# A change to a kernel

A Trainium2 kernel in raw Bass. Each change is traced through the code before it is run; then its result is given, and at the end why.

## The inputs

From the reference program:

~~~python
D_MODEL = 1024
BATCH = 1
SEQ = 512
DEPTH = 2
MEM_LEN = 256
EPS = 1e-6
ROPE_THETA = 500000.0
Q_BLOCK = 128
DIFF_HEADS = 8
DIFF_HEAD_DIM = 64
DIFF_V_DIM = 2 * DIFF_HEAD_DIM
DIFF_ROT_DIM = DIFF_HEAD_DIM // 4
DIFF_QK_WIDTH = DIFF_HEADS * 2 * DIFF_HEAD_DIM
DIFF_V_WIDTH = DIFF_HEADS * DIFF_V_DIM
DIFF_LAMBDA_STD = 0.1
MLA_HEADS = 8
MLA_Q_LORA = 512
MLA_KV_LORA = 256
MLA_NOPE_DIM = 64
MLA_ROPE_DIM = 32
MLA_V_DIM = 64
MLA_QK_DIM = MLA_NOPE_DIM + MLA_ROPE_DIM
MLA_V_WIDTH = MLA_HEADS * MLA_V_DIM
CROSS_HEADS = 4
CROSS_HEAD_DIM = 128
CROSS_WIDTH = CROSS_HEADS * CROSS_HEAD_DIM
N_BRANCHES = 3
FFN_HIDDEN = -(-8 * D_MODEL // (3 * 256)) * 256
IN_SIZES = (DIFF_QK_WIDTH, DIFF_QK_WIDTH, DIFF_V_WIDTH, MLA_Q_LORA, MLA_KV_LORA, MLA_ROPE_DIM, CROSS_WIDTH, N_BRANCHES * D_MODEL)
IN_COLS = sum(IN_SIZES)
IN_SPLIT_POINTS = tuple(sum(IN_SIZES[:j + 1]) for j in range(len(IN_SIZES) - 1))
kernel_name = "hybrid_diffattn_mla_memxattn_gated_trunk"
def setup_inputs(seed: int = 0) -> dict:
    key = jax.random.key(seed)
    ks = iter(jax.random.split(key, 32))
    def w(shape):
        return jax.random.normal(next(ks), shape, jnp.float32) * (shape[-2] ** -0.5)
    def gain(shape):
        return 1.0 + 0.02 * jax.random.normal(next(ks), shape, jnp.float32)
    x = jax.random.normal(next(ks), (BATCH, SEQ, D_MODEL), jnp.float32)
    mem = jax.random.normal(next(ks), (BATCH, MEM_LEN, D_MODEL), jnp.float32)
    offsets = jax.random.randint(next(ks), (BATCH, 1), 0, 1024, dtype=jnp.int32)
    positions = offsets + jnp.arange(SEQ, dtype=jnp.int32)[None, :]
    return {
        "x": x,
        "mem": mem,
        "positions": positions,
        "attn_norm_w": gain((DEPTH, D_MODEL)),
        "w_in": w((DEPTH, D_MODEL, IN_COLS)),
        "diff_lambda": DIFF_LAMBDA_STD * jax.random.normal(next(ks), (DEPTH, 4, DIFF_HEAD_DIM), jnp.float32),
        "diff_subln_w": gain((DEPTH, DIFF_V_DIM)),
        "w_o_diff": w((DEPTH, DIFF_V_WIDTH, D_MODEL)),
        "mla_q_norm_w": gain((DEPTH, MLA_Q_LORA)),
        "mla_w_uq": w((DEPTH, MLA_Q_LORA, MLA_HEADS * MLA_QK_DIM)),
        "mla_kv_norm_w": gain((DEPTH, MLA_KV_LORA)),
        "mla_w_ukv": w((DEPTH, MLA_KV_LORA, MLA_HEADS * (MLA_NOPE_DIM + MLA_V_DIM))),
        "w_o_mla": w((DEPTH, MLA_V_WIDTH, D_MODEL)),
        "mem_norm_w": gain((DEPTH, D_MODEL)),
        "w_mem_kv": w((DEPTH, D_MODEL, 2 * CROSS_WIDTH)),
        "w_o_cross": w((DEPTH, CROSS_WIDTH, D_MODEL)),
        "w_out": w((DEPTH, D_MODEL, D_MODEL)),
        "ffn_norm_w": gain((DEPTH, D_MODEL)),
        "w_gate_up": w((DEPTH, D_MODEL, 2 * FFN_HIDDEN)),
        "w_down": w((DEPTH, FFN_HIDDEN, D_MODEL)),
        "final_norm_w": gain((D_MODEL,)),
    }
def setup_inputs(seed=0):
    import zlib
    import numpy as np
    out = dict(_drawn_inputs(seed))
    spreads = {}
    factors = {'attn_norm_w': 2.793,
     'diff_subln_w': 4.478,
     'mla_q_norm_w': 8.0,
     'mla_kv_norm_w': 8.0,
     'mem_norm_w': 8.0,
     'ffn_norm_w': 2.901,
     'final_norm_w': 2.949}
    for name, (base, spread) in spreads.items():
        noise = np.random.default_rng([zlib.crc32(name.encode()), seed]).standard_normal(out[name].shape)
        drawn = base * np.exp(spread * noise) if base else spread * noise
        out[name] = __import__('jax').numpy.asarray(drawn.astype(out[name].dtype))
    for name, factor in factors.items():
        out[name] = (out[name] * factor).astype(out[name].dtype)
    return out
~~~

## The kernel

This version passes the check below. Parts that the changes do not touch are left out, as marked.

~~~python
import math
from contextlib import ExitStack
import numpy as np
import concourse.bass as bass
from concourse import mybir
F32 = mybir.dt.float32
F32R = mybir.dt.float32r
BF16 = mybir.dt.bfloat16
I32 = mybir.dt.int32
ACT = mybir.ActivationFunctionType
ALU = mybir.AluOpType
AX = mybir.AxisListType
P = 128
D = 1024
SEQ = 512
MEM = 256
DEPTH = 2
# ... lines 18 to 20 left out
NT = SEQ // P
NM = MEM // P
HEADS = 8
CROSS = 4
ROT_D, ROT_M = 16, 32
Q_LORA, KV_LORA = 512, 256
# ... lines 27 to 30 left out
HALF = SEQ // 2
KV_ROWS = ((0, 3), (3, 3), (6, 2))
DIFF_SCALE = 64 ** -0.5
MLA_SCALE = 96 ** -0.5
CROSS_SCALE = 128 ** -0.5
C_CKV, C_XQ = 3584, 3872
# ... lines 37 to 43 stand in the diff
GATES_N, GATES_A, GATES_Z, GATES_B, GATES_L = 0, 1, 4, 5, 19
NOPE, ROPE_M, V_M = 64, 32, 64
CAUSAL = NT * (NT + 1) // 2 * P
G_ATTN, G_FFN, G_MEM, G_Q, G_KV, G_SUB, G_LAM, G_N = 0, 8, 16, 24, 28, 30, 31, 32
GAIN_COLS = DEPTH * G_N + KD
def q_off(t):
    return P * t * (t + 1) // 2
def k_off(j):
    return P * (NT * j - j * (j - 1) // 2)
class Tally:
    def __init__(self, sem, by, before=1, **stages):
        self.sem, self.by, self.start, total = sem, by, {}, 0
        for name, (per, steps) in stages.items():
            self.start[name] = (total, per)
            total += per * steps
        self.total, self.before = total, before
    def at(self, layer, stage, step=0, k=0):
        base, per = self.start[stage]
        return layer * self.total + step * per + (self.before + base + k)
    def index(self, layer, stage, step=0, k=0):
        base, per = self.start[stage]
        return layer * self.total + step * per + (base + k)
    def end(self, layers):
        return self.before + layers * self.total
def build_trunk(nc, x, mem, x_rows, mem_rows, positions, w_in, w_ckv, diff_lambda, w_o_diff, mla_w_uq, mla_w_ukv, w_o_mla, w_mem_kv,
                w_o_cross, w_out, w_gate_up, w_down, gain_cols, out, table_scratch, x_scratch, gate_scratch, rstd_scratch):
    ctx = ExitStack()
    with ctx:
        def sem(name):
            return ctx.enter_context(nc.semaphore(name))
# ... lines 74 to 76 left out
        def here(name, shape, dt=F32):
            t = nc.alloc_sbuf_tensor_at(name, shape, dt, offset=cursor[0])
            size = int(np.prod(shape[1:])) * (2 if dt == BF16 else 4)
            cursor[0] += (size + 31) // 32 * 32
            return t
        x_at = cursor[0]
        xT = here("xT", [P, KD, SEQ])
        def over_x(name, n, dt=F32R):
# ... lines 85 to 91 stand in the diff
        h_lo = here("h_lo", [P, KD, SEQ], F32R)
        raw = [here(f"raw{s}", [P, KD * P]) for s in range(2)]
        w_hi = [here(f"w_hi{s}", [P, KD * P], F32R) for s in range(4)]
        w_lo = [here(f"w_lo{s}", [P, KD * P], F32R) for s in range(4)]
        tables_d = here("tables_d", [P, 2, SEQ])
# ... lines 97 to 108 left out
        ident = here("ident", [P, P])
        mask = here("mask", [P, 2, P])
        ones = here("ones", [P, P])
        ones_r = here("ones_r", [P, P], F32R)
# ... lines 113 to 120 stand in the diff
        pool_mark = here("pool_mark", [P, 4])
        rstd_m = here("rstd_m", [P, MEM])
        assert cursor[0] <= nc.sbuf_usable_end, (cursor[0], nc.sbuf_usable_end)
        def at(name, offset, shape, dt=F32):
            return nc.alloc_sbuf_tensor_at(name, shape, dt, offset=base + offset)
        KB = 1024
# ... lines 127 to 139 left out
        ckv_lo = at("ckv_lo", 52 * KB, [P, KVT, SEQ], F32R)
# ... lines 141 to 146 stand in the diff
        v_lo = at("v_lo", T + 22 * KB, [P, NT, P], F32R)
# ... lines 148 to 150 left out
        mqT = at("mqT", T + 32 * KB, [P, SEQ])
        mkT = at("mkT", T + 34 * KB, [P, SEQ])
# ... lines 153 to 196 left out
        score = [bank("score0"), bank("score1"), bank("score2")]
# ... lines 198 to 203 left out
        SLOTS = dict(N=(5, 1), C=(4, CROSS - 1), A=(6, 1), Z=(9, 1), B=(5, HEADS - 1), L=(5, 1), E=(8, 2), F=(4, 2), G=(4, FT // 2), H=(8, 4))
        slot_hi = Tally(sem("slot_hi"), "act", **SLOTS)
        assert sum(per * steps for per, steps in SLOTS.values()) % 4 == 0
        slot_lo = Tally(sem("slot_lo"), "pool", 2, **SLOTS)
        slot_done = Tally(sem("slot_done"), "pe", **SLOTS)
        tile_done = Tally(sem("tile_done"), "pe", Z=(9, 1))
        uq_copied = Tally(sem("uq_copied"), "act", Z=(4, 1))
        k_nope_copied = Tally(sem("k_nope_copied"), "act", Z=(4, 1))
        mv_high = Tally(sem("mv_high"), "act", Z=(4, 1))
        mv_split = Tally(sem("mv_split"), "ve", Z=(4, 1))
        mq_copied = Tally(sem("mq_copied"), "act", B=(1, HEADS))
# ... lines 215 to 221 stand in the diff
        FLIPS = dict(C=(4, CROSS), B=(7, HEADS))
# ... lines 223 to 225 left out
        ATT = dict(C=(1, CROSS), B=(2, HEADS))
        att_full = Tally(sem("att_full"), "pe", **ATT)
        att_read = Tally(sem("att_read"), "ve", **ATT)
        kv_copied = Tally(sem("kv_copied"), "ve", C=(2, CROSS))
        xq_copied = Tally(sem("xq_copied"), "ve", C=(1, CROSS))
# ... lines 231 to 247 left out
        SQ = dict(C=(1, CROSS), F=(4, 2), H=(2, 4))
        sum_high = Tally(sem("sum_high"), "act", A=(1, 1), N2=(1, 1))
        sum_split = Tally(sem("sum_split"), "ve", A=(1, 1), N2=(1, 1))
        tile_ready = Tally(sem("tile_ready"), "ve", **SQ)
        sq_done = Tally(sem("sq_done"), "act", **SQ)
        sq_added = Tally(sem("sq_added"), "ve", 2, **SQ)
# ... lines 254 to 259 left out
        kv_rooted = Tally(sem("kv_rooted"), "act", A=(2, 1))
# ... lines 261 to 268 stand in the diff
        NORM = dict(A=(QT + KVT, 1), F=(4, 2), H=(2, 4))
# ... lines 270 to 305 left out
        y_scaled = [sem("y_scaled0"), sem("y_scaled1")]
        vec_step = Tally(sem("vec_step"), "ve", N1=(4, 1), C=(2, CROSS), A=(1, 1), P=(14, 1), B=(13, HEADS - 1), L=(7, 1),
                         E=(4, 2), N2=(4, 1), G=(2, FT // 2))
        tallies = [
            sq_done, sq_added, sum_high, sum_split, slot_hi, slot_done, tile_done, uq_copied, k_nope_copied, mv_high, mv_split, mq_copied, low_copied, om_done, score_full, bias_ready,
            exp_done, prob_ready, flip_full, flip_hi, flip_read, att_full, att_read, kv_copied,
            mla_ready, diff_ready, qk_hi, qk_split, x_stored, x_loaded, mem_loaded, xq_copied, v_copied, gate_copied, *gate_stored, gate_n_stored,
            *gate_loaded, gate_scaled, ssq_full, ssq_read, rms_ready, tile_ready, rstd_done, rstd_stored, rstd_loaded, kv_done,
            kv_squared, kv_meaned, kv_rooted, kv_ready, kv_flipped, a_squared, inv_ready, p_scaled, a_added, a_high, a_split, pair_ready, pair_hi, pair_lo, gl_ready, memh_hi, memh_lo,
# ... lines 315 to 318 left out
        def ring(stage, s, e=0):
            first, per = slot_done.start[stage]
            return (first + e * per + s) % 4
        def of_head(n, k):
            return ("Z", 0, (8, 0, 7)[k]) if n == 0 else ("B", n - 1, (0, 1, 3)[k])
        V, Q, K = range(3)
        def flip_of(h, k):
# ... lines 326 to 331 stand in the diff
# ... lines 332 to 336 left out
        def _(sp):
# ... lines 338 to 462 left out
            def low(s):
                for c in range(0, KD * P, 2 * P):
                    cols = slice(c, c + 2 * P)
                    ins = g.tensor_tensor(w_lo[s][:, cols], raw[s % 2][:, cols], w_hi[s][:, cols].bitcast(F32), ALU.subtract)
                ins.then_inc(slot_lo.sem, 1)
# ... lines 468 to 477 left out
        def _(pe):
# ... lines 479 to 528 left out
            def split_sum(split, read, hi, lo):
                pe.wait_ge(sum_split.sem, split)
                pe.wait_ge(ssq_read.sem, read)
                mm(ssq[:, :], ones_r[:, :], hi[:, :], start=True, stop=False)
                mm(ssq[:, :], ones_r[:, :], lo[:, :], start=False, stop=True).then_inc(ssq_full.sem, 1)
# ... lines 534 to 551 stand in the diff
                if part == 0:
                    pe.wait_ge(prob_ready.sem, prob_ready.at(l, "B", h, n + 1))
                fills = ((0,), (1,)) if part == 0 else ((2, 3),)
                for f, js in enumerate(fills):
# ... lines 556 to 563 left out
                pe.wait_ge(flip_read.sem, flip_read.at(l, "B", h, 7))
                pe.wait_ge(att_read.sem, att_read.at(l, "B", h, 1))
                product([(att[:, j * P:SEQ], v_hi[:, j, :], v_lo[:, j, :], pt_hi[:, k_off(j):k_off(j) + SEQ - j * P],
                          pt_lo[:, k_off(j):k_off(j) + SEQ - j * P]) for j in range(NT)]).then_inc(att_full.sem, 1)
            def latent_attend(l, h):
                pe.wait_ge(flip_read.sem, flip_read.at(l, "B", h, 4))
                pe.wait_ge(att_read.sem, att_read.at(l, "B", h))
                for j in range(NT):
                    cols = slice(k_off(j), k_off(j) + SEQ - j * P)
# ... lines 573 to 576 left out
                pe.wait_ge(v_copied.sem, v_copied.at(l, "B", h, 1))
# ... lines 578 to 595 left out
            def latent_keys(l, banks):
                width = KV_LORA + ROPE_M
                pe.wait_ge(exp_done.sem, exp_done.at(l, "B", 0))
                pe.wait_ge(flip_read.sem, flip_read.at(l, "B", 0))
                for s, (k0, n) in enumerate(KV_ROWS):
                    w = ring("A", 3 + s)
                    pe.wait_ge(slot_lo.sem, slot_lo.at(l, "A", 0, 4 + s))
                    for t, b in enumerate(banks):
                        c = slice(t * P, (t + 1) * P)
                        for k in range(n):
                            o, m, first = b[:, 0:width], slice(k * width, (k + 1) * width), k0 + k == 0
# ... lines 607 to 619 left out
            def value_tiles(l, s, banks):
                w = ring("Z", s)
                pe.wait_ge(slot_lo.sem, slot_lo.at(l, "Z", 0, s + 1))
                for t, b in enumerate(banks):
                    pe.wait_ge(k_nope_copied.sem, k_nope_copied.at(l, "Z", 0, t + 1))
                    c = slice(t * P, (t + 1) * P)
                    product([(b[:, :], ckv_hi[:, k, c], ckv_lo[:, k, c], w_hi[w][:, 512 * k:512 * k + 512], w_lo[w][:, 512 * k:512 * k + 512])
                             for k in range(KVT)]).then_inc((tile_done if t < 3 else slot_done).sem, 1)
            def head_squares(l, h):
                pe.wait_ge(a_split.sem, a_split.at(l, "B", h, 1))
                mm(proj[1][:, :], ones_r[:, :], sq_hi[:, :], start=True, stop=True).then_inc(ssq_full.sem, 1)
# ... lines 631 to 637 stand in the diff
                    return ring("B", s, h)
                unit(l, "B", h, 0, 0, (gate_copied, gate_copied.at(l, "B", h)) if h else (diff_ready, diff_ready.at(l, "B", 0, 2)),
                     KD, h_rhs, w=w(0)).then_inc(slot_done.sem, 1)
                if h:
# ... lines 642 to 653 stand in the diff
                causal_flip(l, h, 1, 0)
                unit(l, "B", h, 4, 0, (gate_copied, gate_copied.at(l, "B", h, 1)), 4, h_rhs, stop=False, w=w(4))
                causal_flip(l, h, 1, 1)
                unit(l, "B", h, 4, 0, None, 4, lambda k: h_rhs(k + 4), first=4 * P, start=False, w=w(4)).then_inc(slot_done.sem, 1)
# ... lines 658 to 660 left out
            def last_head(l, h):
                def gate(i, b, free):
                    unit(l, "L", 0, i, b, free, KD, h_rhs).then_inc(slot_done.sem, 1)
                gate(0, 0, (gate_copied, gate_copied.at(l, "L")))
# ... lines 665 to 675 stand in the diff
                causal_flip(l, h, 1, 0)
                unit(l, "L", 0, 4, 0, (gate_copied, gate_copied.at(l, "L", 0, 3)), 4, h_rhs, stop=False)
                causal_flip(l, h, 1, 1)
                unit(l, "L", 0, 4, 0, None, 4, lambda k: h_rhs(k + 4), first=4 * P, start=False).then_inc(slot_done.sem, 1)
                causal_attend(l, h)
                pe.wait_ge(exp_done.sem, exp_done.at(l, "B", h + 1))
# ... lines 682 to 698 left out
                pe.wait_ge(kv_copied.sem, kv_copied.at(l, "C", i, 1))
                pe.wait_ge(xq_copied.sem, xq_copied.at(l, "C", i, 1))
                pe.wait_ge(exp_done.sem, exp_done.at(l, "C", i))
# ... lines 702 to 706 left out
                pe.wait_ge(prob_ready.sem, prob_ready.at(l, "C", i, 1))
# ... lines 708 to 713 left out
                pe.wait_ge(flip_read.sem, flip_read.at(l, "C", i, 4))
                pe.wait_ge(att_read.sem, att_read.at(l, "C", i))
# ... lines 716 to 718 left out
                pe.wait_ge(kv_copied.sem, kv_copied.at(l, "C", i, 2))
# ... lines 720 to 723 left out
                unit(l, "C", i, 0, 0, (kv_copied, kv_copied.at(l, "C", i + 1)), KD, h_rhs).then_inc(slot_done.sem, 1)
# ... lines 725 to 729 left out
                unit(l, "C", i, 3, 1, (kv_copied, kv_copied.at(l, "C", i + 1, 1)), KD, h_rhs).then_inc(slot_done.sem, 1)
# ... lines 731 to 763 left out
                pe.wait_ge(sq_added.sem, sq_added.at(l, "C"))
# ... lines 765 to 784 left out
                    project_mem(l, "C", i, 1, 1, (tile_ready, tile_ready.at(l, "C", i + 1)))
# ... lines 786 to 795 left out
                    pe.wait_ge(flip_read.sem, flip_read.at(l, "C", i, 2))
# ... lines 797 to 813 left out
                query_tiles(l, 3, (proj[1], att), ((diff_ready, diff_ready.at(l, "B", 0, 1)), (mla_ready, mla_ready.at(l, "Z", 0, 2))))
# ... lines 815 to 819 left out
                pe.wait_ge(ssq_read.sem, ssq_read.at(l, "B", 0))
# ... lines 821 to 849 left out
                                pe.wait_ge(ssq_read.sem, ssq_read.at(l, "B", HEADS))
# ... lines 851 to 931 left out
        def _(act):
            sc = nc.scalar
# ... lines 934 to 958 left out
            def exps(l, stage, step, n, k, p, scale):
                _, bias, total, _ = stat[k]
                act.wait_ge(bias_ready.sem, bias_ready.at(l, stage, step, n + 1))
                for t in range(NT):
                    if stage == "C":
                        src, dst = score[t // 2][:, (t % 2) * MEM:(t % 2 + 1) * MEM], p[:, t * MEM:(t + 1) * MEM]
                    else:
                        b, c = {3: (0, 0), 2: (1, 0), 0: (1, 384), 1: (2, 0)}[t]
# ... lines 967 to 972 stand in the diff
            def causal_high(l, h, n, part):
                k = 1 + 3 * n
                if part == 0:
                    act.wait_ge(att_full.sem, att_full.at(l, "B", h, n))
# ... lines 977 to 981 left out
                act.wait_ge(att_full.sem, att_full.at(l, "B", h))
# ... lines 983 to 1004 left out
            def squares(l, stage, step, k, src):
                act.wait_ge(tile_ready.sem, tile_ready.at(l, stage, step, k + 1))
                act.wait_ge(sq_added.sem, sq_added.at(l, stage, step, k))
                scale = (Q_LORA if stage == "C" else D) ** -0.5
# ... lines 1009 to 1021 left out
                act.wait_ge(diff_ready.sem, diff_ready.at(l, "B", h, 1))
                copy(q1[0:64, :], mid[0:64, :]).then_inc(qk_hi.sem, 1)
                copy(q2[64:P, :], mid[64:P, :]).then_inc(qk_hi.sem, 1)
            def key_high(l, h):
                act.wait_ge(diff_ready.sem, diff_ready.at(l, "B", h, 2))
                copy(k1[0:64, :], mid[0:64, :]).then_inc(qk_hi.sem, 1)
                copy(k2[64:P, :], mid[64:P, :]).then_inc(qk_hi.sem, 1)
                copy(k1[64:P, :], mid[0:64, :]).then_inc(qk_hi.sem, 1)
                copy(k2[0:64, :], mid[64:P, :]).then_inc(qk_hi.sem, 1)
            def outs_high(l, k):
                copy(outs_hi[:, k, :], outs[:, k, :]).then_inc(outs_split_hi.sem, 1)
            def att_mla(l, h):
                act.wait_ge(att_full.sem, att_full.at(l, "B", h, 1))
                copy(att_low[0:V_M, :], att[V_M:2 * V_M, :]).then_inc(low_copied.sem, 1)
            def att_square(l, h):
                act.wait_ge(att_full.sem, att_full.at(l, "B", h, 2))
                act.wait_ge(ssq_full.sem, ssq_full.at(l, "B", h))
# ... lines 1039 to 1049 stand in the diff
                copy(sq_hi[0:64, :], a_sq[0:64, :]).then_inc(a_high.sem, 1)
            def head(l, h):
                n = h + 1
                exps(l, "B", h, 0, "m", p_a, MLA_SCALE)
                split_ahead(l, "B", h, 0, h)
                if h:
                    rms(l, "B", h - 1, 0, proj[1])
# ... lines 1057 to 1072 stand in the diff
                att_mla(l, h)
# ... lines 1074 to 1083 left out
            def last_head(l, h):
                exps(l, "B", h, 0, "m", p_a, MLA_SCALE)
                split_ahead(l, "L", 0, 0)
                rms(l, "B", h - 1, 0, proj[1])
                copy_gate(l, "L", 0, 0, 0, 0)
# ... lines 1089 to 1106 stand in the diff
                    act.wait_ge(gate_stored[b].sem, gate_stored[b].at(l, "L"))
                act.wait_ge(gate_n_stored.sem, gate_n_stored.at(l, "N", 0, 16))
                act.wait_ge(mla_ready.sem, mla_ready.at(l, "B", h, 1))
                act.wait_ge(mq_copied.sem, mq_copied.at(l, "B", h, 1))
                for e in range(2):
                    load_gates(l, 0, e)
                store_gate(l, "L", 0, 2, GATES_L + 2)
# ... lines 1114 to 1120 stand in the diff
                causal_high(l, h, 1, 1)
                outs_high(l, SPLIT[11])
                act.wait_ge(att_read.sem, att_read.at(l, "B", h, 1))
                outs_high(l, SPLIT[12])
# ... lines 1125 to 1133 left out
                exps(l, "C", i, 0, "m", p_a, CROSS_SCALE)
            def cross_high(l, i):
                act.wait_ge(att_full.sem, att_full.at(l, "C", i))
# ... lines 1137 to 1139 left out
                act.wait_ge(att_full.sem, att_full.at(l, "C", i))
# ... lines 1141 to 1195 left out
                    act.wait_ge(tile_ready.sem, tile_ready.at(l, "C"))
# ... lines 1197 to 1298 left out
                act.wait_ge(att_read.sem, att_read.at(l, "B", HEADS))
# ... lines 1300 to 1370 left out
            for half in range(2):
                cols, pair_t, t = slice(half * HALF, (half + 1) * HALF), slice(2 * half, 2 * half + 2), 2 * half + 1
# ... lines 1373 to 1386 left out
        def _(ve):
# ... lines 1388 to 1395 left out
            def chain(ins):
                state["n"] += 1
                ins.then_inc(vec_step.sem, 1)
                ve.wait_ge(vec_step.sem, state["origin"] + state["n"])
# ... lines 1400 to 1403 left out
            def rope(dst, src, rows, cos, sin, mask, last):
                ve.wait_ge(last[0].sem, last[1])
# ... lines 1406 to 1408 left out
                return v.tensor_tensor(dst[rows, :], mid[rows, :], rot[rows, :], ALU.add)
            def query_low(l, h):
                for k, (q, hi, lo) in enumerate(((q1, slice(0, 64), slice(64, P)), (q2, slice(64, P), slice(0, 64)))):
                    ve.wait_ge(qk_hi.sem, qk_hi.at(l, "B", h, k + 1))
# ... lines 1413 to 1419 stand in the diff
                    ins = v.tensor_tensor(k_lo[rows, :], mid[rows, :], k[rows, :].bitcast(F32), ALU.subtract)
                ins.then_inc(qk_split.sem, 1)
            def maxima(l, stage, step, n, k, scale):
                top, bias, _, _ = stat[k]
                if stage == "B":
                    for b, (c, tiles) in enumerate(((3 * P, 1), (2 * P, 2), (P, 1))):
                        ve.wait_ge(score_full.sem, score_full.at(l, stage, step, 3 * n + b + 1))
                        s = score[b][:, c:c + tiles * P]
                        ins = v.tensor_tensor(s, s, mask[:, 0:tiles, :].rearrange("p a n -> p (a n)"), ALU.add)
                    chain(ins)
                for t in (range(NT) if stage == "C" else (3, 2, 0, 1)):
                    if stage == "C":
                        src = score[t // 2][:, (t % 2) * MEM:(t % 2 + 1) * MEM]
                    else:
                        b, c = {3: (0, 0), 2: (1, 0), 0: (1, 384), 1: (2, 0)}[t]
                        src = score[b][:, c:c + (t + 1) * P]
                    if stage == "C" and t % 2 == 0:
                        ve.wait_ge(score_full.sem, score_full.at(l, stage, step, t // 2 + 1))
# ... lines 1438 to 1450 stand in the diff
                    ins = v.tensor_scalar(s, s, inv[:, t:t + 1], None, ALU.mult)
                return ins
            def flip_low(l, stage, step, k, dst, src, hi):
                ve.wait_ge(flip_hi.sem, flip_hi.at(l, stage, step, k + 1))
                v.tensor_tensor(dst, src, hi.bitcast(F32), ALU.subtract).then_inc(flip_read.sem, 1)
# ... lines 1456 to 1486 left out
                ve.wait_ge(low_copied.sem, low_copied.at(l, "B", h, 1))
                v.tensor_tensor(outs[half_of(h), 8 + h // 2, :], att[0:V_M, :], att_low[0:V_M, :], ALU.add).then_inc(att_read.sem, 1)
            def out_qk(l, h, which, b, last=None):
                stage, step, s = of_head(h, which)
                ve.wait_ge(slot_done.sem, slot_done.at(l, stage, step, s + 1))
                last = last or (qk_split, qk_split.at(l, "B", h, 1 if which == K else 0))
# ... lines 1493 to 1501 left out
            def norm(l, stage, k0, src, gain, n, hi, lo):
                def low(k):
                    ve.wait_ge(pair_hi.sem, pair_hi.at(l, stage, 0, k0 + k + 1))
                    v.tensor_tensor(lo[:, k, :], pair[:, (k0 + k) % 2, :], hi[:, k, :].bitcast(F32), ALU.subtract).then_inc(pair_lo.sem, 1)
# ... lines 1506 to 1513 left out
            def add_square(l, stage, step, k, acc):
                ve.wait_ge(sq_done.sem, sq_done.at(l, stage, step, k + 1))
                v.tensor_tensor(acc[:, :], acc[:, :], square[:, :], ALU.add).then_inc(sq_added.sem, 1)
                ve.wait_ge(sq_added.sem, sq_added.at(l, stage, step, k + 1))
            def sum_lo_rest(high, dst, src, hi):
                ve.wait_ge(sum_high.sem, high)
                v.tensor_tensor(dst[:, :], src[:, :], hi[:, :].bitcast(F32), ALU.subtract).then_inc(sum_split.sem, 1)
            def outs_low(l, k):
# ... lines 1522 to 1533 stand in the diff
                v.tensor_tensor(a_sq[0:64, :], a_sq[0:64, :], sq_up[0:64, :], ALU.add).then_inc(a_added.sem, 1)
            def square_low(l, h):
                ve.wait_ge(a_high.sem, a_high.at(l, "B", h, 1))
                v.tensor_tensor(sq_hi[64:P, :], a_sq[0:64, :], sq_hi[0:64, :].bitcast(F32), ALU.subtract).then_inc(a_split.sem, 1)
            def out_diff(l, h):
                ve.wait_ge(rms_ready.sem, rms_ready.at(l, "B", h, 1))
                v.scalar_tensor_tensor(one(outs, h), att[:, :], gl[:, G_SUB:G_SUB + 1], rstd[:, :], ALU.mult, ALU.mult).then_inc(att_read.sem, 1)
            def head(l, h):
                n = h + 1
                begin(l, "B", h)
# ... lines 1544 to 1558 stand in the diff
                if h:
# ... lines 1560 to 1569 left out
            def last_head(l, h):
# ... lines 1571 to 1582 stand in the diff
                    outs_low(l, k)
                causal_low(l, h, 1, 0)
                for k in SPLIT[9:11]:
# ... lines 1586 to 1616 left out
                ve.wait_ge(att_full.sem, att_full.at(l, "C", i, 1))
# ... lines 1618 to 1743 left out
            for l in range(DEPTH):
# ... lines 1745 to 1795 left out
                for k in range(KVT):
                    ve.wait_ge(pair_hi.sem, pair_hi.at(l, "A", 0, QT + k + 1))
                    v.scalar_tensor_tensor(ckv_lo[:, k, :], score[1 + k][:, :], gl[:, G_KV + k:G_KV + k + 1], ckv_hi[:, k, :].bitcast(F32),
                                           ALU.mult, ALU.subtract).then_inc(pair_lo.sem, 1)
# ... lines 1800 to 1807 stand in the diff
                out_qk(l, 0, K, proj[0], (mla_ready, mla_ready.at(l, "Z", 0, 3)))
                key_low(l, 0, lambda: out_v(l, 0, 1))
                maxima(l, "B", 0, 0, "m", MLA_SCALE)
# ... lines 1811 to 1911 left out
        for first, name in ((G_ATTN, "attn_norm_w"), (G_FFN, "ffn_norm_w"), (G_MEM, "mem_norm_w"), (G_Q, "mla_q_norm_w"),
                            (G_KV, "mla_kv_norm_w"), (G_SUB, "diff_subln_w")):
# ... lines 1914 to 1916 left out
    for first, rows in layout.items():
# ... lines 1918 to 1920 left out
    widths.update(w_ckv=KV_LORA + ROPE_M, mla_w_ukv=HEADS * NOPE)
# ... lines 1922 to 1955 left out
~~~

## The check

Each version is built for the chip and then run in the instruction-level simulator with its race detector on. The run must end, and the outputs must be finite and agree with the reference within bounds. A version can fail by a data race, a semaphore race, a deadlock, NaN or inf, wrong values, a read of memory that it has not written, or a refusal by the build. The simulator fills memory that was never written with NaN and refuses most reads of bytes that still belong to an earlier tile. The race detector takes semaphore waits and drains, with what follows from them, as order. Queue order serves between TensorE's matmuls and transposes, except in the row-tile case below; on another engine it does not order a compute instruction's write after an earlier compute instruction's read, whatever the distance. It also counts as data races, when nothing orders them, two engines on one PSUM bank and 32-partition quadrant, reads included; two matmuls from different row tiles of one tiling mode into one bank and quadrant; and two Pool instructions in which different Q7 cores both read or both write the same 16 partitions, the cores being counted from each operand's start partition. A wait on an engine's compute instruction covers its earlier compute instructions. Most reads of SBUF or PSUM bytes last written under another tensor's name are refused, padding included.

## Change 1, to the kernel above

~~~diff
--- before.py
+++ after.py
@@ -37,7 +37,7 @@
 T_DQ, T_DK, T_DV, T_CQ, T_XQ, T_GATE = 0, 8, 16, 24, 28, 32
 MASKED = -3.0e38
 LN_EXP = "natural_log_exp_and_others"
-SPLIT = (0, 1, 2, 3, 4, 5, 8, 9, 10, 6, 12, 13, 11, 14, 15, 7)
+SPLIT = (0, 1, 2, 3, 4, 5, 8, 9, 6, 10, 12, 13, 11, 14, 15, 7)
 AHEAD = 3
 WARM = 14
 GATES = 3 * KD
@@ -85,7 +85,7 @@
             return nc.alloc_sbuf_tensor_at(name, [P, SEQ], dt, offset=x_at + n * SEQ * 4)
         q1, q2 = over_x("q1_hi_lo", 0), over_x("q2_lo_hi", 1)
         k1, k2 = over_x("k1_hi_hi", 2), over_x("k2_hi_hi", 3)
-        k1_lo, k2_lo = over_x("k1_lo_zero", 4), over_x("k2_zero_lo", 5)
+        k_lo = over_x("k1_lo_k2_lo", 4)
         gate_out = [over_x(f"gate_out{b}", 6 + b, F32) for b in range(2)]
         h_at = cursor[0]
         h_hi = here("h_hi", [P, KD, SEQ], F32R)
@@ -113,8 +113,8 @@
         gains = here("gains", [P, P])
         gl = here("gl", [P, G_N])
         stat = {k: [here(f"{n}_{k}", [P, NT]) for n in ("top", "bias", "total", "inv")]
-                for k in ("m", "d1", "d2")}
-        lam_scale = here("lam_scale", [P, NT])
+                for k in ("m", "long", "short")}
+        lam_scale = {k: here(f"lam_scale_{k}", [P, NT]) for k in ("long", "short")}
         rstd_n, rstd_n2, kv_mean, kv_scale = (here(n, [P, NT]) for n in ("rstd_n", "rstd_n2", "kv_mean", "kv_scale"))
         warm = here("warm", [P, 1])
         eps = here("eps", [P, 1])
@@ -141,6 +141,7 @@
         T = 56 * KB
         p_a = at("p_a", T, [P, CAUSAL])
         p_b = at("p_b", T + 5 * KB, [P, CAUSAL])
+        p_c = at("p_c", 53 * KB, [P, 6 * P])
         pt_hi = at("pt_hi", T + 10 * KB, [P, CAUSAL], F32R)
         pt_lo = at("pt_lo", T + 15 * KB, [P, CAUSAL], F32R)
         v_hi = at("v_hi", T + 20 * KB, [P, NT, P], F32R)
@@ -215,7 +216,7 @@
         low_copied = Tally(sem("low_copied"), "act", B=(1, HEADS))
         om_done = Tally(sem("om_done"), "pe", E=(4, 2))
         SETS = dict(C=(1, CROSS), B=(3, HEADS))
-        score_full = Tally(sem("score_full"), "pe", C=(2, CROSS), B=(9, HEADS))
+        score_full = Tally(sem("score_full"), "pe", C=(2, CROSS), B=(8, HEADS))
         bias_ready = Tally(sem("bias_ready"), "ve", **SETS)
         exp_done = Tally(sem("exp_done"), "act", C=(4, CROSS), B=(12, HEADS))
         prob_ready = Tally(sem("prob_ready"), "ve", C=(1, CROSS), B=(2, HEADS))
@@ -261,8 +262,8 @@
         kv_ready = Tally(sem("kv_ready"), "ve", Z=(NT, 1))
         kv_flipped = Tally(sem("kv_flipped"), "pe", Z=(3, 1))
         a_squared = Tally(sem("a_squared"), "act", B=(2, HEADS))
-        inv_ready = Tally(sem("inv_ready"), "ve", B=(1, HEADS))
-        p_scaled = Tally(sem("p_scaled"), "act", B=(1, HEADS))
+        inv_ready = Tally(sem("inv_ready"), "ve", B=(2, HEADS))
+        p_scaled = Tally(sem("p_scaled"), "act", B=(2, HEADS))
         a_added = Tally(sem("a_added"), "ve", B=(1, HEADS))
         a_high = Tally(sem("a_high"), "act", B=(1, HEADS))
         a_split = Tally(sem("a_split"), "ve", B=(1, HEADS))
@@ -326,6 +327,16 @@
             return flip[(7 * h + k) % 2]
         def half_of(h):
             return slice(64 * (h % 2), 64 * (h % 2) + 64)
+        def map_tiles(part):
+            if part == "long":
+                return ((score[0][:, 0:512], 0, 3), (score[1][:, 0:512], 1, 3), (score[2][:, 0:256], 0, 1), (score[2][:, 256:512], 1, 1))
+            return ((score[0][:, 0:384], 0, 2), (score[0][:, 384:512], 0, 0), (score[1][:, 0:384], 1, 2), (score[1][:, 384:512], 1, 0))
+        def map_home(part, second, t):
+            if not second:
+                return p_b[:, q_off(t):q_off(t) + (t + 1) * P]
+            if part == "short":
+                return p_a[:, q_off(t):q_off(t) + (t + 1) * P]
+            return p_c[:, 0:512] if t == 3 else p_c[:, 512:768]
         def rope_of(h):
             return slice(ROPE_M * (h % 4), ROPE_M * (h % 4) + ROPE_M)
         def start_counts(engine, by):
@@ -534,18 +545,36 @@
             def flip_bank(l, stage, step, k):
                 pe.wait_ge(flip_read.sem, flip_read.at(l, stage, step, k - 1) if stage == "B" or k else flip_read.at(l, stage, step, 0))
                 return flip_of(step, k) if stage == "B" else flip[k % 2]
-            def causal_scores(l, h, n):
-                pe.wait_ge(exp_done.sem, exp_done.at(l, "B", h, 4 * n))
+            def map_scores(l, h, part):
+                pe.wait_ge(exp_done.sem, exp_done.at(l, "B", h, 4 if part == "long" else 6))
+                upper, lower = slice(0, 64), slice(64, P)
+                for n, (o, second, t) in enumerate(map_tiles(part)):
+                    q, k = ((q1, k1), (q2, k2))[second]
+                    opens = n != 3 if part == "long" else n % 2 == 0
+                    mm(o, q[:, t * P:(t + 1) * P], k[:, 0:(t + 1) * P], start=opens, stop=False)
+                def low(b, c, second, t, k0, width, stop):
+                    rows, q = (lower, q2) if second else (upper, q1)
+                    return mm(score[b][:, c:c + width], q[rows, t * P:(t + 1) * P], k_lo[rows, k0:k0 + width], start=False, stop=stop)
+                if part == "long":
+                    low(0, 0, 0, 3, 0, 256, False)
+                    low(2, 256, 1, 1, 0, 256, False)
+                    low(0, 256, 0, 3, 256, 256, True).then_inc(score_full.sem, 1)
+                    low(1, 0, 1, 3, 0, 256, False)
+                    low(2, 0, 0, 1, 0, 256, True).then_inc(score_full.sem, 1)
+                    low(1, 256, 1, 3, 256, 256, True).then_inc(score_full.sem, 1)
+                else:
+                    for t, c, last in ((2, 0, False), (0, 384, True)):
+                        for second in range(2):
+                            ins = low(second, c, second, t, 0, (t + 1) * P, last)
+                            if last:
+                                ins.then_inc(score_full.sem, 1)
+            def causal_scores(l, h):
+                pe.wait_ge(exp_done.sem, exp_done.at(l, "B", h))
                 for b, group in enumerate(((3,), (2, 0), (1,))):
                     for t in group:
                         o = score[b][:, 384 * (t == 0):384 * (t == 0) + (t + 1) * P]
                         cols = slice(t * P, (t + 1) * P)
-                        if n == 0:
-                            ins = mm(o, mqT[0:96, cols], mkT[0:96, 0:(t + 1) * P], start=t != 0, stop=t == group[-1])
-                        else:
-                            q, k, k_lo = ((q1, k1, k1_lo), (q2, k2, k2_lo))[n - 1]
-                            mm(o, q[:, cols], k[:, 0:(t + 1) * P], start=t != 0, stop=False)
-                            ins = mm(o, q[:, cols], k_lo[:, 0:(t + 1) * P], start=False, stop=t == group[-1])
+                        ins = mm(o, mqT[0:96, cols], mkT[0:96, 0:(t + 1) * P], start=t != 0, stop=t == group[-1])
                     ins.then_inc(score_full.sem, 1)
             def causal_flip(l, h, n, part):
                 p, k0 = (p_a, 1) if n == 0 else (p_b, 4)
@@ -631,7 +660,7 @@
             def latent_scores(l, h):
                 pe.wait_ge(mla_ready.sem, mla_ready.at(l, "B", h, 1))
                 pe.wait_ge(mq_copied.sem, mq_copied.at(l, "B", h, 1))
-                causal_scores(l, h, 0)
+                causal_scores(l, h)
             def head(l, h):
                 n = h + 1
                 def w(s):
@@ -642,12 +671,12 @@
                     pe.wait_ge(diff_ready.sem, diff_ready.at(l, "B", h, 2))
                     head_squares(l, h - 1)
                 pe.wait_ge(qk_split.sem, qk_split.at(l, "B", h, 2))
-                causal_scores(l, h, 1)
+                map_scores(l, h, "long")
                 causal_flip(l, h, 0, 0)
                 unit(l, "B", h, 1, 1, (ssq_read, ssq_read.at(l, "B", h)) if h else (v_copied, v_copied.at(l, "B", 0, 1)),
                      KD, h_rhs, w=w(1)).then_inc(slot_done.sem, 1)
                 causal_flip(l, h, 0, 1)
-                causal_scores(l, h, 2)
+                map_scores(l, h, "short")
                 unit(l, "B", h, 2, 0, (v_copied, v_copied.at(l, "B", n, 1)), KD, h_rhs, w=w(2)).then_inc(slot_done.sem, 1)
                 latent_attend(l, h)
                 unit(l, "B", h, 3, 1, (diff_ready, diff_ready.at(l, "B", n, 1)), KD, h_rhs, w=w(3)).then_inc(slot_done.sem, 1)
@@ -665,11 +694,11 @@
                 pe.wait_ge(diff_ready.sem, diff_ready.at(l, "B", h, 2))
                 head_squares(l, h - 1)
                 pe.wait_ge(qk_split.sem, qk_split.at(l, "B", h, 2))
-                causal_scores(l, h, 1)
+                map_scores(l, h, "long")
                 causal_flip(l, h, 0, 0)
                 gate(1, 1, (ssq_read, ssq_read.at(l, "B", h)))
                 causal_flip(l, h, 0, 1)
-                causal_scores(l, h, 2)
+                map_scores(l, h, "short")
                 gate(2, 0, (gate_copied, gate_copied.at(l, "L", 0, 1)))
                 latent_attend(l, h)
                 gate(3, 1, (gate_copied, gate_copied.at(l, "L", 0, 2)))
@@ -967,6 +996,12 @@
                         src, dst = score[b][:, c:c + (t + 1) * P], p[:, q_off(t):q_off(t) + (t + 1) * P]
                     sc.activation(dst, src, ACT.Exp, bias=bias[:, t:t + 1], scale=scale,
                                   accum_out=total[:, t:t + 1]).then_inc(exp_done.sem, 1)
+            def map_exps(l, h, part):
+                _, bias, total, _ = stat[part]
+                act.wait_ge(bias_ready.sem, bias_ready.at(l, "B", h, 2 if part == "long" else 3))
+                for c, (src, second, t) in enumerate(map_tiles(part)):
+                    sc.activation(map_home(part, second, t), src, ACT.Exp, bias=bias[:, c:c + 1], scale=DIFF_SCALE,
+                                  accum_out=total[:, c:c + 1]).then_inc(exp_done.sem, 1)
             def flip_high(l, stage, step, k, dst, src):
                 act.wait_ge(flip_full.sem, flip_full.at(l, stage, step, k + 1))
                 copy(dst, src).then_inc(flip_hi.sem, 1)
@@ -1039,11 +1074,12 @@
                 act.wait_ge(att_read.sem, att_read.at(l, "B", h, 1))
                 sc.activation(a_sq[0:64, :], att[0:64, :], ACT.Square, scale=float(P) ** -0.5).then_inc(a_squared.sem, 1)
                 sc.activation(sq_up[0:64, :], att[64:P, :], ACT.Square, scale=float(P) ** -0.5).then_inc(a_squared.sem, 1)
-            def scale_first(l, h):
-                act.wait_ge(inv_ready.sem, inv_ready.at(l, "B", h, 1))
-                for t in range(NT):
-                    s = p_b[:, q_off(t):q_off(t) + (t + 1) * P]
-                    ins = sc.activation(s, s, ACT.Copy, scale=stat["d1"][3][:, t:t + 1])
+            def scale_first(l, h, part):
+                act.wait_ge(inv_ready.sem, inv_ready.at(l, "B", h, 1 if part == "long" else 2))
+                for c, (_, second, t) in enumerate(map_tiles(part)):
+                    if not second:
+                        s = map_home(part, 0, t)
+                        ins = sc.activation(s, s, ACT.Copy, scale=stat[part][3][:, c:c + 1])
                 ins.then_inc(p_scaled.sem, 1)
             def att_sum_high(l, h):
                 act.wait_ge(a_added.sem, a_added.at(l, "B", h, 1))
@@ -1057,16 +1093,17 @@
                 query_rows(l, n)
                 causal_high(l, h, 0, 0)
                 act.wait_ge(flip_full.sem, flip_full.at(l, "B", h))
-                exps(l, "B", h, 1, "d1", p_b, DIFF_SCALE)
+                map_exps(l, h, "long")
                 split_ahead(l, "B", h, 1, h)
                 causal_high(l, h, 0, 1)
-                scale_first(l, h)
+                scale_first(l, h, "long")
                 if h:
                     act.wait_ge(att_read.sem, att_read.at(l, "B", h))
                     outs_high(l, h - 1)
                 act.wait_ge(flip_full.sem, flip_full.at(l, "B", h, 4))
-                exps(l, "B", h, 2, "d2", p_a, DIFF_SCALE)
+                map_exps(l, h, "short")
                 split_ahead(l, "B", h, 2, h)
+                scale_first(l, h, "short")
                 query_high(l, n)
                 copy_gate(l, "B", h, 2, 0, 0)
                 split_ahead(l, "B", h, 3, h)
@@ -1089,18 +1126,20 @@
                 causal_high(l, h, 0, 0)
                 store_gate(l, "L", 0, 0, GATES_L)
                 act.wait_ge(flip_full.sem, flip_full.at(l, "B", h))
-                exps(l, "B", h, 1, "d1", p_b, DIFF_SCALE)
+                map_exps(l, h, "long")
                 split_ahead(l, "L", 0, 1)
                 copy_gate(l, "L", 0, 1, 1, 1)
                 causal_high(l, h, 0, 1)
                 split_ahead(l, "L", 0, 2)
-                scale_first(l, h)
+                scale_first(l, h, "long")
                 act.wait_ge(flip_full.sem, flip_full.at(l, "B", h, 4))
-                exps(l, "B", h, 2, "d2", p_a, DIFF_SCALE)
+                map_exps(l, h, "short")
                 store_gate(l, "L", 0, 1, GATES_L + 1)
+                scale_first(l, h, "short")
                 copy_gate(l, "L", 0, 2, 0, 2)
                 split_ahead(l, "L", 0, 3)
                 att_mla(l, h)
+                act.wait_ge(att_read.sem, att_read.at(l, "B", h))
                 for k in SPLIT[6:9]:
                     outs_high(l, k)
                 for b in range(2):
@@ -1114,7 +1153,6 @@
                 causal_high(l, h, 1, 0)
                 copy_gate(l, "L", 0, 3, 1, 3)
                 split_ahead(l, "L", 0, 4)
-                act.wait_ge(att_read.sem, att_read.at(l, "B", h))
                 for k in SPLIT[9:11]:
                     outs_high(l, k)
                 store_gate(l, "L", 0, 3, GATES_L + 3)
@@ -1413,7 +1451,7 @@
                     ins = v.tensor_tensor(q[lo, :], mid[hi, :], q[hi, :].bitcast(F32), ALU.subtract)
                 ins.then_inc(qk_split.sem, 1)
             def key_low(l, h, between=None):
-                for n, (k, k_lo, rows) in enumerate(((k1, k1_lo, slice(0, 64)), (k2, k2_lo, slice(64, P)))):
+                for n, (k, rows) in enumerate(((k1, slice(0, 64)), (k2, slice(64, P)))):
                     if n and between:
                         between()
                     ve.wait_ge(qk_hi.sem, qk_hi.at(l, "B", h, 3 if n == 0 else 6))
@@ -1438,13 +1476,33 @@
                     ins = v.tensor_reduce(top[:, t:t + 1], src, AX.X, ALU.max)
                 chain(ins)
                 v.tensor_scalar(bias[:, :], top[:, :], -scale, None, ALU.mult).then_inc(bias_ready.sem, 1)
+            def map_maxima(l, h, part):
+                top, bias, _, _ = stat[part]
+                full = 3 if part == "long" else 6
+                if part == "long":
+                    ve.wait_ge(score_full.sem, score_full.at(l, "B", h, full + 1))
+                    v.tensor_tensor(score[0][:, 384:512], score[0][:, 384:512], mask[:, 0, :], ALU.add)
+                    ve.wait_ge(score_full.sem, score_full.at(l, "B", h, full + 3))
+                    v.tensor_tensor(score[1][:, 384:512], score[1][:, 384:512], mask[:, 0, :], ALU.add)
+                    halves = score[2][:, :].rearrange("p (a n) -> p a n", a=2)
+                    chain(v.tensor_tensor(halves[:, :, 128:256], halves[:, :, 128:256], mask[:, :, :], ALU.add))
+                else:
+                    ve.wait_ge(score_full.sem, score_full.at(l, "B", h, full + 2))
+                    for b in range(2):
+                        s = score[b][:, 256:512]
+                        ins = v.tensor_tensor(s, s, mask[:, :, :].rearrange("p a n -> p (a n)"), ALU.add)
+                    chain(ins)
+                for c, (src, _, _) in enumerate(map_tiles(part)):
+                    ins = v.tensor_reduce(top[:, c:c + 1], src, AX.X, ALU.max)
+                chain(ins)
+                v.tensor_scalar(bias[:, :], top[:, :], -DIFF_SCALE, None, ALU.mult).then_inc(bias_ready.sem, 1)
             def invert(l, stage, step, n, k):
                 _, _, total, inv = stat[k]
                 ve.wait_ge(exp_done.sem, exp_done.at(l, stage, step, 4 * (n + 1)))
                 chain(v.reciprocal(inv[:, :], total[:, :]))
-            def invert_first(l, h):
-                ve.wait_ge(exp_done.sem, exp_done.at(l, "B", h, 8))
-                v.reciprocal(stat["d1"][3][:, :], stat["d1"][2][:, :]).then_inc(inv_ready.sem, 1)
+            def invert_maps(l, h, part):
+                ve.wait_ge(exp_done.sem, exp_done.at(l, "B", h, 8 if part == "long" else 12))
+                v.reciprocal(stat[part][3][:, :], stat[part][2][:, :]).then_inc(inv_ready.sem, 1)
             def normalise(p, inv, off, size):
                 for t in range(NT):
                     s = p[:, off(t):off(t) + size(t)]
@@ -1522,12 +1580,14 @@
                 ve.wait_ge(outs_split_hi.sem, outs_split_hi.at(l, "E", 0, SPLIT.index(k) + 1))
                 v.tensor_tensor(outs_lo[:, k, :], outs[:, k, :], outs_hi[:, k, :].bitcast(F32), ALU.subtract).then_inc(outs_split.sem, 1)
             def both_maps(l, h):
-                invert(l, "B", h, 2, "d2")
-                chain(v.tensor_scalar(lam_scale[:, :], stat["d2"][3][:, :], gl[:, G_LAM:G_LAM + 1], None, ALU.mult))
-                ve.wait_ge(p_scaled.sem, p_scaled.at(l, "B", h, 1))
-                for t in range(NT):
-                    s = slice(q_off(t), q_off(t) + (t + 1) * P)
-                    ins = v.scalar_tensor_tensor(p_b[:, s], p_a[:, s], lam_scale[:, t:t + 1], p_b[:, s], ALU.mult, ALU.add)
+                for n, part in enumerate(("long", "short")):
+                    ve.wait_ge(inv_ready.sem, inv_ready.at(l, "B", h, n + 1))
+                    chain(v.tensor_scalar(lam_scale[part][:, :], stat[part][3][:, :], gl[:, G_LAM:G_LAM + 1], None, ALU.mult))
+                    ve.wait_ge(p_scaled.sem, p_scaled.at(l, "B", h, n + 1))
+                    for c, (_, second, t) in enumerate(map_tiles(part)):
+                        if second:
+                            first = map_home(part, 0, t)
+                            ins = v.scalar_tensor_tensor(first, map_home(part, 1, t), lam_scale[part][:, c:c + 1], first, ALU.mult, ALU.add)
                 ins.then_inc(prob_ready.sem, 1)
             def square_add(l, h):
                 ve.wait_ge(a_squared.sem, a_squared.at(l, "B", h, 2))
@@ -1544,15 +1604,16 @@
                 invert(l, "B", h, 0, "m")
                 normalise(p_a, stat["m"][3], q_off, lambda t: (t + 1) * P).then_inc(prob_ready.sem, 1)
                 out_v(l, n, 0)
-                maxima(l, "B", h, 1, "d1", DIFF_SCALE)
+                map_maxima(l, h, "long")
                 if h:
                     out_diff(l, h - 1)
                 causal_low(l, h, 0, 0)
-                invert_first(l, h)
+                invert_maps(l, h, "long")
                 latent_rows(l, n)
                 causal_low(l, h, 0, 1)
-                maxima(l, "B", h, 2, "d2", DIFF_SCALE)
+                map_maxima(l, h, "short")
                 out_qk(l, n, Q, proj[1])
+                invert_maps(l, h, "short")
                 both_maps(l, h)
                 query_low(l, n)
                 att_mla(l, h)
@@ -1571,12 +1632,13 @@
                 begin(l, "L")
                 invert(l, "B", h, 0, "m")
                 normalise(p_a, stat["m"][3], q_off, lambda t: (t + 1) * P).then_inc(prob_ready.sem, 1)
-                maxima(l, "B", h, 1, "d1", DIFF_SCALE)
+                map_maxima(l, h, "long")
                 out_diff(l, h - 1)
                 causal_low(l, h, 0, 0)
                 causal_low(l, h, 0, 1)
-                invert_first(l, h)
-                maxima(l, "B", h, 2, "d2", DIFF_SCALE)
+                invert_maps(l, h, "long")
+                map_maxima(l, h, "short")
+                invert_maps(l, h, "short")
                 both_maps(l, h)
                 att_mla(l, h)
                 for k in SPLIT[6:9]:
@@ -1800,8 +1862,6 @@
                 ve.wait_ge(kv_flipped.sem, kv_flipped.at(l, "Z", 0, 3))
                 ve.wait_ge(mla_ready.sem, mla_ready.at(l, "Z", 0, 2))
                 rope(mkT, score[0], slice(64, 96), cos_m, sin_m, SHUF_M, (qk_split, qk_split.at(l, "B", 0, 1))).then_inc(mla_ready.sem, 1)
-                v.memset(k1_lo[64:P, :].bitcast(F32), 0.0)
-                v.memset(k2_lo[0:64, :].bitcast(F32), 0.0)
                 latent_rows(l, 0)
                 for t, b in enumerate(latent_bank):
                     latent_value_low(l, t, b)
~~~

### Trace

1. The hunks, in order.
- `SPLIT`: entries 8 and 9 swap, so 6 precedes 10.
- `k1_lo`, `k2_lo` become one `k_lo` at slot 4 over `xT`.
- `stat` keys become "long" and "short"; one `lam_scale` per part.
- New `p_c`, `[P, 768]` fp32 at 53 KB.
- `score_full` B: 9 to 8 per head.
- `inv_ready`, `p_scaled`: 1 to 2 per head.
- New `map_tiles` (slices of `score[0..2]`) and `map_home` (`p_a`, `p_b`, `p_c`).
- PE: new `map_scores`; `causal_scores` keeps the latent set; callers updated (three hunks).
- ACT: new `map_exps`; `scale_first` per part; both heads updated; in `last_head` the `att_read` wait moves ahead of `SPLIT[6:9]`.
- DVE: `key_low` writes `k_lo`; new `map_maxima`, `invert_maps`; `both_maps` rewritten; callers updated; two memsets removed.

2. Counts per head. `score_full`: 3 + 3 + 2 = 8. `exp_done`: 4 + 4 + 4 = 12. `bias_ready`: 3. `inv_ready` and `p_scaled`: 2 each. `vec_step` B is 13: before, the changed calls chained 2 + 2 (maxima) + 2 (`invert` d2, `lam_scale`) = 6; now 2 + 2 + 2 = 6. `maxima` waits on `3 * n + b + 1` with n = 0, giving 1..3. All constants agree.

3. Does `p_c` fit? 53 KB = 54272 and 768 × 4 = 3072, so it ends at 57344 = T, clear of `p_a`. `ckv_lo` starts at 52 KB = 53248 with `[P, KVT, 512]` × 4 bytes. With `KV_LORA` 256 over 128 partitions KVT = 2, matching `512 * k` in a 1024-wide slot, so it spans 53248..57344 and `p_c` lies inside it. Is `ckv_lo` dead before `p_c` is written? The printed reader is `value_tiles`, stage Z. ACT's first write follows `bias_ready` 2, which follows `score_full` 6, a later PE instruction than any stage Z matmul; a wait covers earlier ones. In layer 1 `ckv_lo` is rewritten for both k on DVE, after DVE's own `p_c` reads and many `chain` waits. Each `p_c` read follows a `p_c` write. Other tensors of lines 127 to 139 are left out.

4. `p_c` between heads. ACT writes it for head h+1 after `bias_ready`, a DVE instruction later than `both_maps(h)`, which covers those reads.

5. The PE wait for "short": `exp_done.at(l, "B", h, 6)`. Within a head, counts 1..4 are latent, 5 reads `score[0]`, 6 reads `score[1]`, 7 and 8 read `score[2]`. "short" writes only banks 0 and 1, so 6 frees both. ACT on `score[2]` meanwhile is another bank. The next latent scores wait for all 12. "long" waits 4, which also covers DVE's latent maxima through `bias_ready`.

6. Written-bits. The Trainium skill, "PSUM — Partial Sum Buffer", says a first matmul clears the bits of the whole bank and a later one without the flag overwrites where clear. "long": n = 0, 1, 2 open banks 0, 1, 2; n = 3 writes `score[2][256:512]` onto clear bits and overwrites. "short": n = 0 opens bank 0, n = 1 overwrites 384:512; n = 2 and 3 do likewise in bank 1. All low terms then add onto set bits.

7. Values. `q1` holds hi in 0:64 and lo in 64:128, `k1` holds hi twice, so the full matmul gives (hi + lo)·k_hi. The low term `q1[0:64]`·`k_lo[0:64]` equals the old zero-padded product, and likewise `q2[64:128]`·`k_lo[64:128]`. `key_low` writes both halves under the new name, and PE waits `qk_split` 2. The memsets carried no waits, and no padding is read now.

8. Row tiles. The low matmuls contract 64 rows, upper at partition 0 and lower at 64: two row tiles of one mode. The check does not take queue order across row tiles, and counts two such matmuls into one bank and quadrant as a race. By bank:
- "short": upper always bank 0, lower always bank 1 (`low(second, c, second, ...)`).
- "long" bank 0: both upper. Bank 1: both lower.
- "long" bank 2: `low(2, 256, 1, 1, 0, 256, False)` is lower; `low(2, 0, 0, 1, 0, 256, True)` is upper. Both write all 128 partitions.

Issue sequence: U0, L2, U0, L1, U2, L1. Is L2 ordered before U2? No `pe.wait_ge` stands between them. Queue order does not serve between L2 and U2, which are on different row tiles. The increment on U0 is not awaited by PE. The same Trainium skill page warns that different row tiles cannot use one bank together without software synchronisation, and that disjoint columns of a bank still collide. The spacing of two matmuls is distance, not order. The bodies of `mm` are left out; on the printed lines this pair is unordered at l = 0, h = 0, at h = 3 and at h = 7 alike.

9. DVE entry to the banks. "long": count 4 comes from U0, the last write to bank 0; count 6 from the last instruction, covering banks 1 and 2. "short": waits 8, the last. Masks: t = 3 diagonal at 384:512; t = 1 at 128:256 of each half; t = 2 at 256:384 and t = 0 at 384:512 form `256:512`. Each op has one PSUM input. ACT follows `bias_ready`, after the chained reduces.

10. `p_a` overwrite. "short" writes t = 2 and t = 0 after `flip_full` 4, as needed for the latent transposes. `p_b` "long" keeps `flip_full.at(l, "B", h)`, covering the previous head's flips.

11. Same-engine order. `scale_first` reads the exps' output after `inv_ready`, which follows `exp_done` 8 or 12. `both_maps` waits `inv_ready` on its own reciprocal, chains `lam_scale`, then waits `p_scaled`. Columns c match between `total`, `inv` and `lam_scale`. `total` is rewritten next head behind `bias_ready`. Cycle test: `scale_first("short")` needs DVE past `out_qk(l, n, Q, ...)`, which needs slot 1 of stage B, issued on PE before "short" scores. `query_high` comes later and is needed by `query_low`, after `both_maps`; nothing waits backwards.

12. `SPLIT[6:9]` is now (8, 9, 6). `outs` 6 comes from `out_diff(l, 6)`, whose increment meets `att_read.at(l, "B", 7)`, the moved wait; DVE issues it early in `last_head`. Tile 10 was written at h = 5. `outs_low` finds its count through `SPLIT.index`. PE's use of the order is left out.

13. Weighing. Counts, values, written-bits and the `p_c` alias close. One fault stays: the lower-tile and upper-tile matmuls into `score[2]` with no wait between them, present on every schedule from the first "long" call. Only a detector that credits the intervening matmuls as order would spare it. The forecast is a data race on PSUM bank `score[2]`.

Verdict before the run: it fails with a data race (chance of passing: 33 in 100).

### Result

The version failed with a data race.

~~~text
PsumBankConflict: PSUM bank conflict (core 0): PE WRITE(score2) and the earlier PE WRITE(score2) both use PSUM bank 4, partitions 0-31, and nothing orders them: the earlier instruction is PE instruction #960 and engine PE is only synchronized with PE instructions through #930. PSUM collision: two Tensor Engine matmuls from different row tiles (stationary operands at SBUF partitions 64 and 0, tiling mode 64x128) write the same PSUM bank quadrant (partitions 0-127 and 0-127) without ordering. The PE array runs different row tiles of one tiling mode concurrently; on trn2 this is NRT error 1004 (PSUM_COLLISION) at 4 or more fp32 columns per matmul and silently wrong sums at 1-2 columns.
Prior Instruction I-2703 :  PE Matmult out=[dt.float32@score2_set+256:[[512, 128], [1, 256]]] in=[dt.float32r@k1_lo_k2_lo_54_set+32768:[[512, 64], [1, 256]], dt.float32r@q2_lo_hi_51_set+32896:[[512, 64], [1, 128]]] start_tensor_calc=False stop_tensor_calc=False tile_size=(64, 128) tile_position=(64, 0) 
Current Instruction I-2706 :  PE Matmult out=[dt.float32@score2_set:[[512, 128], [1, 256]]] in=[dt.float32r@k1_lo_k2_lo_54_set:[[512, 64], [1, 256]], dt.float32r@q1_hi_lo_50_set+128:[[512, 64], [1, 128]]] start_tensor_calc=False stop_tensor_calc=True tile_size=(64, 128) tile_position=(0, 0)  update:S[score_full]++1
~~~

## Trying a fix

Step 8 found this. I-2703 is `low(2, 256, 1, 1, 0, 256, False)`, instruction #960, and I-2706 is `low(2, 0, 0, 1, 0, 256, True)`; PE is synchronized only through #930. PE must wait on the intervening bank 0 increment, count 4, which covers #960.

~~~diff
--- before.py
+++ after.py
@@ -561,4 +561,5 @@
                     low(0, 256, 0, 3, 256, 256, True).then_inc(score_full.sem, 1)
                     low(1, 0, 1, 3, 0, 256, False)
+                    pe.wait_ge(score_full.sem, score_full.at(l, "B", h, 4))
                     low(2, 0, 0, 1, 0, 256, True).then_inc(score_full.sem, 1)
                     low(1, 256, 1, 3, 256, 256, True).then_inc(score_full.sem, 1)
~~~

Count 4 comes from `low(0, 256, 0, 3, 256, 256, True)`, issued after the lower-tile write and before the wait, so there is no self-deadlock. No count changes, and increments 5 and 6 follow the wait in program order. In "short" each bank keeps one row tile; between heads `exp_done` orders the sets. The remaining risk is a fault hidden behind this one, likeliest in the left-out tensors that may share bytes with `p_c`. Chance of passing: 80 in 100.

The patched version passed the check.

The run confirms that waiting for count 4 before the upper-tile write closes the fault; the patched version was not run on a chip. It cures the fault and keeps the whole change; it also makes that write wait for the second bank 0 low term, which the fault alone does not require. "PE must wait on the intervening bank 0 increment" is too strong: an increment on the lower-tile matmul itself, awaited by PE, would also order the pair. The forecast's worry about tensors sharing bytes with `p_c` guessed at left-out lines; the check reports nothing there.

## Why change 1 failed

The Trainium skill, "PSUM — Partial Sum Buffer", gives the rule: different row tiles may not use one bank together, and software must order them. Before the change the zero-padded low terms contracted 128 rows, so queue order served.

An increment on a matmul fires at its completion, and matmuls complete in program order, so a later matmul's increment covers this one.

On a chip the hazard exists; whether these two would overlap with two 256-column matmuls between them was not run.

The trace in hindsight. Step 8 decided it: sorting the `low` calls by bank and row tile isolated the pair in `score[2]`, and its order U0, L2, U0, L1, U2, L1 fits the ids I-2703 and I-2706, which leave two matmuls between them. The result settles step 13's doubt: intervening matmuls are not credited as order. Step 8 rested on the unprinted `mm`; the message confirms tile size (64, 128). Step 3 (other tensors near `p_c`, other `ckv_lo` readers) and step 12 (PE's use of `SPLIT`) rested on left-out lines; the patched version keeps that code, so the check accepts it. The trace named no second fault, and the run of the patched version showed none.

To carry over. When full-height matmuls are replaced by matmuls on different row tiles, here 64 rows starting at partitions 0 and 64, list each PSUM bank's writers by row tile. Where both tiles are of one tiling mode and write one bank and quadrant, even at disjoint columns, look for an explicit PE drain between the two writes, or for a PE wait, before the later write, on an increment of the earlier matmul or of one issued after it, or on another engine's increment that itself follows such an increment.
